# A change to a kernel

A Trainium2 kernel in Tile for eight cores. Each change is traced through the code before it is run; then its result is given, and at the end why.

## The inputs

From the reference program:

~~~python
D_MODEL = 1024
BATCH = 1
SEQ = 512
DEPTH = 2
N_META = 16
CHUNK = 64
SUB = 16
RET_HEADS = 4
RET_DK = 128
RET_DV = 128
GLA_HEADS = 4
GLA_DK = 64
GLA_DV = 128
GLA_GATE_RANK = 16
GLA_TAU = 16.0
D_FF = 2816
CONV_W = 3
ROPE_BASE = 10000.0
EPS = 1e-6
RET_QK = RET_HEADS * RET_DK
RET_V = RET_HEADS * RET_DV
GLA_QK = GLA_HEADS * GLA_DK
GLA_V = GLA_HEADS * GLA_DV
D_MIX = RET_V + GLA_V
IN_SPLITS = (RET_QK, RET_QK, RET_V, RET_V, GLA_QK, GLA_QK, GLA_V, GLA_V, GLA_GATE_RANK)
IN_WIDTH = 2 * RET_QK + 2 * RET_V + 2 * GLA_QK + 2 * GLA_V + GLA_GATE_RANK
kernel_name = "hybrid_retention_gla_convffn"
_drawn_inputs = setup_float32
def setup_float32(seed: int = 0) -> dict:
    key = jax.random.key(0)
    ks = jax.random.split(key, 18)
    nrm = lambda k, shape, s: jax.random.normal(k, shape, jnp.float32) * s
    gain = lambda k, shape: 1.0 + 0.02 * jax.random.normal(k, shape, jnp.float32)
    return {
        "x": nrm(ks[0], (BATCH, SEQ, D_MODEL), 1.0),
        "meta_tokens": nrm(ks[1], (N_META, D_MODEL), 1.0),
        "pre_mix_norm": gain(ks[2], (DEPTH, D_MODEL)),
        "w_in": nrm(ks[3], (DEPTH, D_MODEL, IN_WIDTH), D_MODEL ** -0.5),
        "gla_gate_w2": nrm(ks[4], (DEPTH, GLA_GATE_RANK, GLA_QK), GLA_GATE_RANK ** -0.5),
        "gla_gate_b": nrm(ks[5], (DEPTH, GLA_QK), 0.1),
        "ret_norm_w": gain(ks[6], (DEPTH, RET_V)),
        "gla_norm_w": gain(ks[7], (DEPTH, GLA_V)),
        "w_out": nrm(ks[8], (DEPTH, D_MIX, D_MODEL), D_MIX ** -0.5),
        "post_mix_norm": gain(ks[9], (DEPTH, D_MODEL)),
        "pre_ffn_norm": gain(ks[10], (DEPTH, D_MODEL)),
        "ffn_up": nrm(ks[11], (DEPTH, D_MODEL, 2 * D_FF), D_MODEL ** -0.5),
        "ffn_conv_w": nrm(ks[12], (DEPTH, CONV_W, 2 * D_FF), CONV_W ** -0.5),
        "ffn_conv_b": nrm(ks[13], (DEPTH, 2 * D_FF), 0.02),
        "ffn_down": nrm(ks[14], (DEPTH, D_FF, D_MODEL), D_FF ** -0.5),
        "post_ffn_norm": gain(ks[15], (DEPTH, D_MODEL)),
    }
def setup_float32(seed=0):
    import zlib
    import numpy as np
    out = dict(_drawn_inputs(seed))
    spreads = {}
    factors = {'ret_norm_w': 2.885, 'gla_norm_w': 3.08, 'post_ffn_norm': 2.822}
    for name, (base, spread) in spreads.items():
        noise = np.random.default_rng([zlib.crc32(name.encode()), seed]).standard_normal(out[name].shape)
        drawn = base * np.exp(spread * noise) if base else spread * noise
        out[name] = __import__('jax').numpy.asarray(drawn.astype(out[name].dtype))
    for name, factor in factors.items():
        out[name] = (out[name] * factor).astype(out[name].dtype)
    return out
def setup_inputs():
    return {k: jnp.asarray(v).astype(jnp.bfloat16) for k, v in setup_float32(0).items()}
~~~

## The kernel

This version passes the check below. Parts that the changes do not touch are left out, as marked.

~~~python
import numpy as np
import ml_dtypes
from concourse import mybir
import concourse.bass as bass
BF = mybir.dt.bfloat16
F32 = mybir.dt.float32
ACT = mybir.ActivationFunctionType
ALU = mybir.AluOpType
GROUPS = [list(range(8))]
D = 1024
L = 528
DFF = 2816
FT = [128, 128, 96]
EPS = 1e-6
def input_shard_spec():
    s = ("core_a", "core_b", "hbm")
    return {"x": (None, s, None), "meta_tokens": (s, None)}
def _tables():
    bf = ml_dtypes.bfloat16
    ident = np.eye(128, dtype=np.float32)
    perm = np.zeros((128, 128), np.float32)
    for m in range(128):
        perm[(m + 64) % 128, m] = 1.0
# ... lines 24 to 30 stand in the diff
    c, s = np.cos(ang), np.sin(ang)
    rope = np.zeros((8, 128, 2 * L), np.float32)
    scal = np.zeros((8, 128, 4), np.float32)
    zb = np.zeros((8, 2, 128), np.float32)
    for core in range(8):
        if core < 4:
            rope[core, :64, :L] = c
            rope[core, 64:, :L] = c
            rope[core, :64, L:] = -s
            rope[core, 64:, L:] = s
# ... lines 41 to 44 left out
            z0 = np.log(g16 / (1.0 - g16))
            hi = np.float32(np.float32(z0).astype(bf))
            zb[core, 0, :] = hi
            zb[core, 1, :] = z0 - hi
        else:
            rope[core, :, :L] = 1.0
            scal[core, :64, 0] = 64.0 ** -0.5
            scal[core, :, 2] = 1.0
    return common, rope.astype(bf), scal, zb.astype(bf)
def kernel(tc, ins, outs):
    nc = tc.nc
    out = outs[0]
    common, rope, scal, zb = _tables()
    t_common = nc.inline_tensor(common, name="t_common")
    t_rope = nc.inline_tensor(rope, name="t_rope")
    t_scal = nc.inline_tensor(scal, name="t_scal")
    t_zb = nc.inline_tensor(zb, name="t_zb")
# ... lines 62 to 64 left out
    q_off = nc.s_assert_within(pid * 128 + f * 1792 - f * pid * 64, 0, 2304, skip_runtime_bounds_check_because="pid in range(8)")
    k_off = nc.s_assert_within(pid * 128 + 512 + f * 1536 - f * pid * 64, 0, 2560, skip_runtime_bounds_check_because="pid in range(8)")
    v_off = nc.s_assert_within(pid * 128 + 1024 + f * 1024, 0, 2944, skip_runtime_bounds_check_because="pid in range(8)")
    g_off = nc.s_assert_within(pid * 128 + 1536 + f * 1024, 0, 3456, skip_runtime_bounds_check_because="pid in range(8)")
    h64 = nc.s_assert_within(h * 64, 0, 192, skip_runtime_bounds_check_because="pid in range(8)")
    h128 = nc.s_assert_within(h * 128, 0, 384, skip_runtime_bounds_check_because="pid in range(8)")
    f_off = nc.s_assert_within(pid * 352, 0, 2464, skip_runtime_bounds_check_because="pid in range(8)")
    p1 = nc.s_assert_within(pid, 0, 7, skip_runtime_bounds_check_because="pid in range(8)")
    import contextlib
# ... lines 74 to 149 stand in the diff
        nc.vector.memset(gah[:], 0.0)
        nc.vector.memset(gah[32:34, :], 1.0)
        A2 = cp.tile([128, 4, 128], BF, name="A2")
# ... lines 153 to 159 stand in the diff
            for k in range(8):
                nc.tensor.transpose(xT[:, k, :], xt[:, 128 * k:128 * k + 128], ident[0:66, 0:66])
            nc.vector.tensor_copy(hT[:], xT[:])
# ... lines 163 to 181 stand in the diff
            return col8.unsqueeze(2).to_broadcast([128, 8, 66])
        def rstd(pp, sqt, scale):
            ms = pp.tile([128, 66], F32, name="ms")
# ... lines 185 to 194 stand in the diff
            sq = sp.tile([128, 8, 66], BF, name="sq")
            nc.scalar.activation(sq[:], hT[:], ACT.Square)
            r = rstd(pp, sq, 1.0 / D)
# ... lines 198 to 204 stand in the diff
                for j in range(2):
                    incs.append(cc.remote_dma_broadcast_einops(
                        evs[j][:], hn[:, 4 * j:4 * j + 4], remote_sem=cc.sems[j], repeat="R p k f -> S p R k f"))
                for j in range(2):
                    cc.wait_inc(cc.sems[j], incs[j], acquire=[evs[j][:]])
            return evs
        def residual(pp, y, wcol):
            sq = sp.tile([128, 8, 66], BF, name="sq")
            nc.scalar.activation(sq[:], y, ACT.Square)
            yw = sp.tile([128, 8, 66], F32, name="yw")
            nc.vector.tensor_mul(yw[:], y, bw(wcol))
            r = rstd(pp, sq, 1.0 / D)
            t = sp.tile([128, 8, 66], F32, name="yt")
            nc.vector.tensor_mul(t[:], yw[:], bk(r[:]))
            nc.vector.tensor_add(hT[:], hT[:], t[:])
        def x8(ap):
            return ap[:, 16:L].rearrange("p (c j) -> p c j", j=64)
        def m8(ap):
            return ap[:, 0:16].rearrange("p (c j) -> p c j", j=2)
        def evk(evs, k):
            return evs[k // 4][:, :, k % 4, :]
        def proj(pp, evs, w, col, m, tag):
            t = pp.tile([128, 8, 128], F32, name=tag, tag="pj")
            for hh in range(2):
                for k in range(8):
                    nc.tensor.matmul(t[0:m, 4 * hh:4 * hh + 4, 0:66], w[:, k, col:col + m],
# ... lines 231 to 237 stand in the diff
                    t = pp.tile([128, 2, 512], F32, name=tag, tag="pj")
                    for hh in range(2):
                        nc.tensor.matmul(t[0:m, hh, 0:264], lhsT, rhs[:, 264 * hh:264 * hh + 264], start=True, stop=True)
                    return t[0:m, :, 0:264]
                def l2(ap):
                    return ap.rearrange("p (a b) -> p a b", a=2)
# ... lines 244 to 272 stand in the diff
                mc = mp.tile([128, 8, 8, 2], BF, name="mc")
                for jj in range(2):
                    nc.gpsimd.tensor_copy(mc[:, 4 * jj:4 * jj + 4], evs[jj][:, :, :, 0:2].rearrange("p r k t -> p k r t"))
                for k in range(8):
# ... lines 277 to 351 stand in the diff
                    i, j = c // 2, c % 2
                    for a in range(4):
# ... lines 354 to 364 stand in the diff
                                         mask[ps_, :].unsqueeze(1).to_broadcast([64, 4, 64]))
                am = mp.tile([16, 16], BF, name="am")
                nc.vector.tensor_mul(am[:], at[0:16, 4, 0:16], mask[0:16, 0:16])
# ... lines 368 to 374 stand in the diff
                    nc.scalar.copy(Sb[:], S[:])
                    sts.append(Sb)
                    if c == 7:
                        break
                    i, j = c // 2, c % 2
                    kv = p1b.tile([128, 128], F32, name="kv", tag="s1")
                    nc.tensor.matmul(kv[:], ktb[64 * j:64 * j + 64, i, :], vb[64 * j:64 * j + 64, i, :], start=True, stop=True)
# ... lines 382 to 394 stand in the diff
                nc.scalar.activation(sq[:], of, ACT.Square)
                ms = pp.tile([128, 2, 512], F32, name="oms", tag="pj")
# ... lines 397 to 411 stand in the diff
                cc.wait_inc(cc.sems[0], inc, acquire=[mr[:]])
            with tc.psum_pool(name=f"po{l}", bufs=1) as pp:
                y = pp.tile([128, 8, 128], F32, name="y")
                for m in range(8):
                    for k in range(8):
                        nc.tensor.matmul(y[:, m, 0:66], wo[:, k, 128 * m:128 * m + 128], mr[:, k, :], start=(k == 0), stop=(k == 7))
# ... lines 418 to 478 stand in the diff
~~~

## The check

Each version is built for the chip and then run in the instruction-level simulator with its race detector on. The run must end, and the outputs must be finite and agree with the reference within bounds. A version can fail by a data race, a semaphore race, a deadlock, NaN or inf, wrong values, a read of memory that it has not written, or a refusal by the build. The simulator fills memory that was never written with NaN and refuses most reads of bytes that still belong to an earlier tile. Tile gives a tile its slot at its first write; tiles of one tag take their slots in the order in which the code first writes them, while other ready work may be reordered; a deadlock over slots is found when the kernel is built.

## Change 1, to the kernel above

~~~diff
--- before.py
+++ after.py
@@ -24,7 +24,27 @@
     mask = np.zeros((128, 64), np.float32)
     for p in range(128):
         mask[p, (p % 64):] = 1.0
-    common = np.concatenate([ident, perm, mask], axis=1).astype(bf)
+    j = np.arange(64)[:, None]
+    cols = []
+    for t in range(64):
+        cols.append((j <= t).astype(np.float32) - (j <= 16 * (t // 16) + 7))
+    for a in range(4):
+        for t in range(16 * (a + 1)):
+            cols.append((j <= 16 * a + 7).astype(np.float32) - (j <= t))
+    for t in range(64):
+        cols.append((j <= 63).astype(np.float32) - (j <= t))
+    for t in range(64):
+        cols.append((j <= t).astype(np.float32))
+    mx = np.concatenate(cols, axis=1)
+    mx = np.concatenate([mx, mx], axis=0)
+    jm = np.arange(128)[:, None]
+    cols = [(jm <= t).astype(np.float32) - (jm <= 7) for t in range(16)]
+    cols += [(jm <= 7).astype(np.float32) - (jm <= t) for t in range(16)]
+    cols += [(jm <= 15).astype(np.float32) - (jm <= t) for t in range(16)]
+    mm = np.concatenate(cols, axis=1)
+    mm[16:] = 0.0
+    sel = np.concatenate([(jm < 64).astype(np.float32), (jm >= 64).astype(np.float32)], axis=1)
+    common = np.concatenate([ident, perm, mask, mx, mm, sel], axis=1).astype(bf)
     half = 64
     inv = (10000.0 ** (-np.arange(half, dtype=np.float32) / half)).astype(np.float32)
     ang = np.arange(L, dtype=np.float32)[None, :] * inv[:, None]
@@ -74,76 +94,97 @@
     with contextlib.ExitStack() as es:
         cp = es.enter_context(tc.sbuf_pool(name="const", bufs=1))
         wp = es.enter_context(tc.sbuf_pool(name="wts", bufs=2))
-        wd = es.enter_context(tc.sbuf_pool(name="wdn", bufs=1))
         rp = es.enter_context(tc.sbuf_pool(name="row", bufs=1))
         mp = es.enter_context(tc.sbuf_pool(name="mix", bufs=1))
         sp = es.enter_context(tc.sbuf_pool(name="small", bufs=1))
         ap = es.enter_context(tc.sbuf_pool(name="xch", bufs=1))
+        def dep(a, b, cls):
+            tc.add_manual_dep(a.ins, b.ins.name, mybir.DependencyInfo(cls, mybir.DependencyReason.DATA), reason="order")
+        NOSYNC, SYNC = mybir.DependencyClass.NoSync, mybir.DependencyClass.Sync
+        tab = {"cur": None, "acts": []}
+        def preload(name):
+            p = nc.scalar.preload_act_table_set(name)
+            for a in tab["acts"]:
+                dep(p, a, NOSYNC)
+            tab["cur"], tab["acts"] = p, []
+        def act(*a, **kw):
+            r = nc.scalar.activation(*a, **kw)
+            if tab["cur"] is not None:
+                dep(r, tab["cur"], NOSYNC)
+            tab["acts"].append(r)
+            return r
         xt = cp.tile([66, D], BF, name="xt")
+        nc.sync.dma_start(xt[2:66, :], ins["x"][0, :, :])
         nc.sync.dma_start(xt[0:2, :], ins["meta_tokens"][:, :])
-        nc.sync.dma_start(xt[2:66, :], ins["x"][0, :, :])
-        com = cp.tile([128, 320], BF, name="com")
-        nc.sync.dma_start(com[:], t_common[:, :])
+        com = cp.tile([128, 722], BF, name="com")
+        nc.scalar.dma_start(com[:], t_common[:, :])
         ident, perm, mask = com[:, 0:128], com[:, 128:256], com[:, 256:320]
+        mx, mm, sel = com[:, 320:672], com[:, 672:720], com[:, 720:722]
         vrow = cp.tile([64, 128], BF, name="vrow")
         for i, nm in enumerate(("pre_mix_norm", "post_mix_norm", "pre_ffn_norm", "post_ffn_norm")):
             nc.scalar.dma_start(vrow[16 * i:16 * i + 16, :], ins[nm][:, :].rearrange("l (k p) -> (l k) p", p=128))
-        rp_t = cp.tile([128, 2 * L], BF, name="rope")
-        nc.scalar.dma_start(rp_t[:], t_rope[bass.ds(p1, 1), :, :].rearrange("o p c -> (o p) c"))
         sc = cp.tile([128, 4], F32, name="scal")
         nc.scalar.dma_start(sc[:], t_scal[bass.ds(p1, 1), :, :].rearrange("o p c -> (o p) c"))
-        crow = cp.tile([60, 128], BF, name="crow")
+        preload("natural_log_exp_and_others")
+        crow = cp.tile([52, 128], BF, name="crow")
         nc.vector.memset(crow[:], 0.0)
-        wtiles = []
-        for l in range(2):
+        w2l = cp.tile([34, 2, 128], BF, name="w2l")
+        nc.vector.memset(w2l[:], 0.0)
+        zbt = cp.tile([34, 128], BF, name="zbt")
+        nc.vector.memset(zbt[:], 0.0)
+        nc.gpsimd.dma_start(w2l[0:16, :, 0:64], ins["gla_gate_w2"][:, :, bass.ds(h64, 64)].rearrange("l r c -> r l c"))
+        nc.gpsimd.dma_start(w2l[32:33, :, 0:64], ins["gla_gate_b"][:, bass.ds(h64, 64)].unsqueeze(0))
+        nc.gpsimd.dma_start(zbt[32:34, :], t_zb[bass.ds(p1, 1), :, :].rearrange("o p c -> (o p) c"))
+        rp_t = cp.tile([128, 2 * L], BF, name="rope")
+        wtiles = [{}, {}]
+        def gated(ins_, gate):
+            if gate is not None:
+                dep(ins_, gate, SYNC)
+        def load_wi(l, gate=None):
             wi = wp.tile([128, 8, 528], BF, name="wi")
             win = ins["w_in"]
+            gated(nc.sync.dma_start(wi[:, :, 512:528], win[l, :, 3584:3600].rearrange("(k p) c -> p k c", p=128)), gate)
             for j, off in enumerate((q_off, k_off, v_off, g_off)):
-                nc.sync.dma_start(wi[:, :, 128 * j:128 * j + 128],
-                                  win[l, :, bass.ds(off, 128)].rearrange("(k p) c -> p k c", p=128))
-            nc.sync.dma_start(wi[:, :, 512:528], win[l, :, 3584:3600].rearrange("(k p) c -> p k c", p=128))
-            w2 = wp.tile([34, 128], BF, name="w2")
-            nc.vector.memset(w2[:], 0.0)
-            w2l = wp.tile([34, 128], BF, name="w2l")
-            nc.vector.memset(w2l[:], 0.0)
-            nc.scalar.dma_start(w2l[0:16, 0:64], ins["gla_gate_w2"][l, :, bass.ds(h64, 64)])
-            nc.scalar.dma_start(w2l[32:33, 0:64], ins["gla_gate_b"][l:l + 1, bass.ds(h64, 64)])
-            zbt = wp.tile([34, 128], BF, name="zbt")
-            nc.vector.memset(zbt[:], 0.0)
-            nc.scalar.dma_start(zbt[32:34, :], t_zb[bass.ds(p1, 1), :, :].rearrange("o p c -> (o p) c"))
-            nc.vector.scalar_tensor_tensor(w2[:], w2l[:], sc[0:34, 2:3], zbt[:], ALU.mult, ALU.add)
-            if l == 0:
-                r = 0
-                for ll in range(2):
-                    for a in range(2):
-                        o1 = f_off + a * DFF
-                        for w in range(4):
-                            src = ins["ffn_conv_w"][ll, w:w + 1, :] if w < 3 else ins["ffn_conv_b"][ll:ll + 1, :]
-                            nc.scalar.dma_start(crow[r:r + 2, :], src[:, bass.ds(o1, 256)].rearrange("o (i p) -> (o i) p", p=128))
-                            nc.scalar.dma_start(crow[r + 2:r + 3, 0:96], src[:, bass.ds(o1 + 256, 96)])
-                            r += 3
-                for ll in range(2):
-                    nc.scalar.dma_start(crow[48 + ll:49 + ll, :], ins["ret_norm_w"][ll:ll + 1, bass.ds(h128, 128)])
-                    nc.scalar.dma_start(crow[50 + ll:51 + ll, :], ins["gla_norm_w"][ll:ll + 1, bass.ds(h128, 128)])
-            wo = wd.tile([128, 8, D], BF, name="wo")
-            nc.sync.dma_start(wo[:], ins["w_out"][l, :, :].rearrange("(k p) c -> p k c", p=128))
+                gated(nc.sync.dma_start(wi[:, :, 128 * j:128 * j + 128],
+                                        win[l, :, bass.ds(off, 128)].rearrange("(k p) c -> p k c", p=128)), gate)
+            wtiles[l]["wi"] = wi
+        def load_wo(l, gate=None):
+            wo = wp.tile([128, 8, D], BF, name="wo")
+            for j in range(4):
+                gated(nc.sync.dma_start(wo[:, 2 * j:2 * j + 2, :],
+                                        ins["w_out"][l, 256 * j:256 * j + 256, :].rearrange("(k p) c -> p k c", p=128)), gate)
+            wtiles[l]["wo"] = wo
+        def load_ffn(l, gate=None):
             up = wp.tile([128, 8, 704], BF, name="up")
             for a in range(2):
-                nc.sync.dma_start(up[:, :, 352 * a:352 * a + 352],
-                                  ins["ffn_up"][l, :, bass.ds(f_off + a * DFF, 352)].rearrange("(k p) c -> p k c", p=128))
-            dn = wd.tile([128, 8, 3, D], BF, name="dn")
-            dsrc = ins["ffn_down"][l, :, :].rearrange("(r x) c -> x r c", x=352)
-            for i in range(3):
-                nc.sync.dma_start(dn[0:FT[i], :, i, :], dsrc[128 * i:128 * i + FT[i], :, :])
-            wtiles.append((wi, w2, wo, up, dn))
+                for kh_ in range(2):
+                    gated(nc.sync.dma_start(up[:, 4 * kh_:4 * kh_ + 4, 352 * a:352 * a + 352],
+                                            ins["ffn_up"][l, 512 * kh_:512 * kh_ + 512, bass.ds(f_off + a * DFF, 352)]
+                                            .rearrange("(k p) c -> p k c", p=128)), gate)
+            dn = wp.tile([128, 3, D], BF, name="dn")
+            dsrc = ins["ffn_down"]
+            gated(nc.sync.dma_start(dn[:, 0:2, :], dsrc[l, bass.ds(f_off, 256), :].rearrange("(i p) c -> p i c", p=128)), gate)
+            gated(nc.sync.dma_start(dn[0:96, 2, :], dsrc[l, bass.ds(f_off + 256, 96), :]), gate)
+            wtiles[l]["up"], wtiles[l]["dn"] = up, dn
+        load_wi(0)
+        nc.sync.dma_start(rp_t[:], t_rope[bass.ds(p1, 1), :, :].rearrange("o p c -> (o p) c"))
+        cw = ins["ffn_conv_w"][:, :, :].rearrange("l w (a f) -> l a w f", a=2)
+        cbs = ins["ffn_conv_b"][:, :].rearrange("l (a f) -> l a f", a=2)
+        for l in range(2):
+            for a in range(2):
+                r = 6 * (2 * l + a)
+                nc.gpsimd.dma_start(crow[r:r + 6, :], cw[l, a, :, bass.ds(f_off, 256)].rearrange("w (i p) -> w i p", p=128))
+                r = 24 + 3 * (2 * l + a)
+                nc.gpsimd.dma_start(crow[r:r + 3, 0:96], cw[l, a, :, bass.ds(f_off + 256, 96)])
+        for l in range(2):
+            nc.gpsimd.dma_start(crow[36 + 4 * l:40 + 4 * l, :], cbs[l, :, bass.ds(f_off, 256)].rearrange("a (i p) -> a i p", p=128))
+            nc.gpsimd.dma_start(crow[44 + 2 * l:46 + 2 * l, 0:96], cbs[l, :, bass.ds(f_off + 256, 96)])
+        nc.gpsimd.dma_start(crow[48:50, :], ins["ret_norm_w"][:, bass.ds(h128, 128)])
+        nc.gpsimd.dma_start(crow[50:52, :], ins["gla_norm_w"][:, bass.ds(h128, 128)])
         ones = cp.tile([128, 128], BF, name="ones")
         nc.vector.memset(ones[:], 1.0)
-        zer = cp.tile([128, 512], BF, name="zer")
-        nc.gpsimd.memset(zer[:], 0.0)
-        smask = cp.tile([128, L], F32, name="smask")
-        nc.gpsimd.memset(smask[:], 1.0)
-        nc.gpsimd.memset(smask[:, 0:1], 0.0)
-        nc.gpsimd.memset(smask[:, 16:L].rearrange("p (c j) -> p c j", j=64)[:, :, 0:1], 0.0)
+        zer = cp.tile([128, 320], BF, name="zer")
+        nc.vector.memset(zer[:], 0.0)
         epst = cp.tile([128, 1], F32, name="epst")
         nc.vector.memset(epst[:], EPS)
         gah = cp.tile([34, L], BF, name="gah")
@@ -153,7 +194,7 @@
         nc.vector.memset(A2[:], 0.0)
         hT = rp.tile([128, 8, 66], F32, name="hT")
         nv = cp.tile([128, 64], F32, name="nv")
-        cv = cp.tile([128, 60], F32, name="cv")
+        cv = cp.tile([128, 52], F32, name="cv")
         hw_ = cp.tile([128, 2], F32, name="hnw")
         with tc.psum_pool(name="ps0", bufs=1) as pp:
             xT = pp.tile([128, 8, 66], BF, name="xT")
@@ -163,19 +204,30 @@
             vT = pp.tile([128, 64], BF, name="vT")
             nc.tensor.transpose(vT[:], vrow[:], ident[0:64, 0:64])
             nc.vector.tensor_copy(nv[:], vT[:])
-            cT = pp.tile([128, 60], BF, name="cT")
-            nc.tensor.transpose(cT[:], crow[:], ident[0:60, 0:60])
-            nc.vector.tensor_copy(cv[:], cT[:])
-        hd = sp.tile([128, 2], F32, name="hd")
-        nc.vector.tensor_sub(hd[:], cv[:, 48:50], cv[:, 50:52])
-        nc.vector.scalar_tensor_tensor(hw_[:], hd[:], sc[:, 1:2], cv[:, 50:52], ALU.mult, ALU.add)
-        for l in range(2):
-            wi = wtiles[l][0]
+        def late_setup():
+            with tc.psum_pool(name="ps1", bufs=1) as pp:
+                cT = pp.tile([128, 52], BF, name="cT")
+                nc.tensor.transpose(cT[:], crow[:], ident[0:52, 0:52])
+                nc.vector.tensor_copy(cv[:], cT[:])
+            hd = sp.tile([128, 2], F32, name="hd")
+            nc.vector.tensor_sub(hd[:], cv[:, 48:50], cv[:, 50:52])
+            nc.vector.scalar_tensor_tensor(hw_[:], hd[:], sc[:, 1:2], cv[:, 50:52], ALU.mult, ALU.add)
+        def prep(l):
+            w2 = cp.tile([34, 128], BF, name=f"w2_{l}")
+            nc.vector.scalar_tensor_tensor(w2[:], w2l[:, l, :], sc[0:34, 2:3], zbt[:], ALU.mult, ALU.add)
+            wtiles[l]["w2"] = w2
+            wi = wtiles[l]["wi"]
             rs = sp.tile([128, 8], F32, name="rs")
             nc.vector.reduce_sum(rs[:], wi[:, :, 256:384], axis=mybir.AxisListType.X)
             rs2 = sp.tile([128, 8], F32, name="rs2")
             nc.vector.tensor_scalar(rs2[:], rs[:], sc[:, 1:2], 1.0 / 128.0, ALU.mult, ALU.mult)
             nc.vector.tensor_sub(wi[:, :, 256:384], wi[:, :, 256:384], rs2[:].unsqueeze(2).to_broadcast([128, 8, 128]))
+        def conv_col(l, a, w, i):
+            if w < 3:
+                c = 6 * (2 * l + a) + 2 * w + i if i < 2 else 24 + 3 * (2 * l + a) + w
+            else:
+                c = 36 + 4 * l + 2 * a + i if i < 2 else 44 + 2 * l + a
+            return cv[0:FT[i], c:c + 1]
         def bk(ap66):
             return ap66.unsqueeze(1).to_broadcast([128, 8, 66])
         def bw(col8):
@@ -185,10 +237,11 @@
             for k in range(8):
                 nc.tensor.matmul(ms[:], ones[:], sqt[:, k, :], start=(k == 0), stop=(k == 7))
             ln = sp.tile([128, 66], F32, name="lnr")
-            nc.scalar.activation(ln[:], ms[:], ACT.Ln, bias=epst[:], scale=scale)
+            act(ln[:], ms[:], ACT.Ln, bias=epst[:], scale=scale)
             r = sp.tile([128, 66], F32, name="rr")
-            nc.scalar.activation(r[:], ln[:], ACT.Exp, scale=-0.5)
+            act(r[:], ln[:], ACT.Exp, scale=-0.5)
             return r
+        last = {}
         def norm_send(pp, wcol):
             hwt = sp.tile([128, 8, 66], F32, name="hwt")
             nc.vector.tensor_mul(hwt[:], hT[:], bw(wcol))
@@ -198,7 +251,7 @@
             hn = sp.tile([128, 8, 66], BF, name="hn")
             evs = [ap.tile([128, 8, 4, 66], BF, name=f"ev{j}") for j in range(2)]
             for j in range(2):
-                nc.vector.tensor_mul(hn[:, 4 * j:4 * j + 4], hwt[:, 4 * j:4 * j + 4],
+                last["hn"] = nc.vector.tensor_mul(hn[:, 4 * j:4 * j + 4], hwt[:, 4 * j:4 * j + 4],
                                      r[:].unsqueeze(1).to_broadcast([128, 4, 66]))
             with tc.collective(replica_groups=GROUPS, shared_outs=[e[:] for e in evs], sems=2) as cc:
                 incs = []
@@ -231,7 +284,8 @@
                                      evk(evs, k)[:, 4 * hh:4 * hh + 4, :], start=(k == 0), stop=(k == 7))
             return t
         def mixer(l, evs):
-            wi, w2, wo, _, _ = wtiles[l]
+            W = wtiles[l]
+            wi, w2, wo = W["wi"], W["w2"], W["wo"]
             mrg = mp.tile([128, 8, 66], BF, name="mrg")
             with tc.psum_pool(name=f"pm{l}", bufs=2) as pp, tc.psum_pool(name=f"pn{l}", bufs=4) as p1b:
                 def lin2(tag, lhsT, rhs, m=128):
@@ -244,29 +298,66 @@
                 ga = proj(pp, evs, wi, 512, 16, "ga")
                 nc.scalar.copy(x8(gah[0:16]), ga[0:16, :, 2:66])
                 nc.scalar.copy(m8(gah[0:16]), ga[0:16, :, 0:2])
-                z = lin2("z", w2[:], gah[:])
-                az = mp.tile([128, L], F32, name="az")
-                nc.scalar.activation(l2(az[:]), z, ACT.Abs)
-                tz = mp.tile([128, L], F32, name="tz")
-                nc.vector.tensor_scalar(l2(tz[:]), z, 0.0, -144.0, ALU.min, ALU.max)
-                nc.scalar.activation(az[:], az[:], ACT.Exp, scale=-1.0)
-                nc.scalar.activation(az[:], az[:], ACT.Ln, bias=1.0)
-                nc.vector.tensor_sub(tz[:], tz[:], az[:])
-                cum = mp.tile([128, L], F32, name="cum")
-                nc.vector.tensor_tensor_scan(cum[:], smask[:], tz[:], 0.0, ALU.mult, ALU.add)
                 q = proj(pp, evs, wi, 0, 128, "q")
                 qb = mp.tile([128, L], BF, name="qb")
                 nc.scalar.copy(x8(qb[:]), q[:, :, 2:66])
                 nc.scalar.copy(m8(qb[:]), q[:, :, 0:2])
+                zt = pp.tile([128, 8, 128], F32, name="zt", tag="pj")
+                for i in range(5):
+                    lo_ = 16 + 128 * i if i < 4 else 0
+                    nc.tensor.matmul(zt[:, i, :], gah[:, lo_:lo_ + 128], w2[:], start=True, stop=True)
+                z = zt[:, 0:5, :]
+                az = mp.tile([128, 5, 128], F32, name="az")
+                nc.scalar.activation(az[:], z, ACT.Abs)
+                tz = mp.tile([128, 5, 128], F32, name="tz")
+                nc.vector.tensor_scalar(tz[:], z, 0.0, -144.0, ALU.min, ALU.max)
+                act(az[:], az[:], ACT.Exp, scale=-1.0)
+                act(az[:], az[:], ACT.Ln, bias=1.0)
+                la = mp.tile([128, 5, 128], F32, name="la")
+                nc.vector.tensor_sub(la[:], tz[:], az[:])
+                lhi = mp.tile([128, 5, 128], BF, name="lhi")
+                nc.scalar.copy(lhi[:], la[:])
+                llo = mp.tile([128, 5, 128], BF, name="llo")
+                nc.vector.tensor_sub(llo[:], la[:], lhi[:])
                 kk = proj(pp, evs, wi, 128, 128, "k")
                 kb = mp.tile([128, L], BF, name="kb")
                 nc.scalar.mul(x8(kb[:]), kk[:, :, 2:66], sc[:, 0:1])
                 nc.scalar.mul(m8(kb[:]), kk[:, :, 0:2], sc[:, 0:1])
+                def rope_(src, tag):
+                    t1 = mp.tile([128, L], BF, name="t1" + tag)
+                    nc.gpsimd.tensor_mul(t1[:], src[:], rp_t[:, 0:L])
+                    rps = lin2(tag, perm, src[:])
+                    t2 = mp.tile([128, L], BF, name="t2" + tag)
+                    nc.vector.tensor_mul(l2(t2[:]), rps, l2(rp_t[:, L:2 * L]))
+                    r = mp.tile([128, L], BF, name="r" + tag)
+                    nc.vector.tensor_add(r[:], t1[:], t2[:])
+                    return r
+                qr = rope_(qb, "rq")
+                kr = rope_(kb, "rk")
+                ee = mp.tile([128, 8, 352], BF, name="ee")
+                for c in range(8):
+                    i, rows = c // 2, slice(64 * (c % 2), 64 * (c % 2) + 64)
+                    X = p1b.tile([128, 352], F32, name="X", tag="s1")
+                    nc.tensor.matmul(X[:], lhi[rows, i, :], mx[rows, :], start=True, stop=False)
+                    nc.tensor.matmul(X[:], llo[rows, i, :], mx[rows, :], start=False, stop=True)
+                    act(ee[:, c, :], X[:], ACT.Exp, scale=1.0 / 16)
+                Xm = p1b.tile([128, 64], F32, name="Xm", tag="s1")
+                nc.tensor.matmul(Xm[:, 0:48], lhi[0:16, 4, :], mm[0:16, :], start=True, stop=False)
+                nc.tensor.matmul(Xm[:, 0:48], llo[0:16, 4, :], mm[0:16, :], start=False, stop=True)
+                em = mp.tile([128, 48], BF, name="em")
+                act(em[:], Xm[:, 0:48], ACT.Exp, scale=1.0 / 16)
+                Xd = p1b.tile([128, 8], F32, name="Xd", tag="s1")
+                for i in range(4):
+                    nc.tensor.matmul(Xd[:, 2 * i:2 * i + 2], lhi[:, i, :], sel, start=True, stop=False)
+                    nc.tensor.matmul(Xd[:, 2 * i:2 * i + 2], llo[:, i, :], sel, start=False, stop=True)
+                dec = mp.tile([128, 8], F32, name="dec")
+                act(dec[:], Xd[:], ACT.Exp, scale=1.0 / 16)
                 v = p1b.tile([128, 4, 128], F32, name="v", tag="s1")
-                for c in range(8):
+                for i in range(4):
                     for k in range(8):
-                        nc.tensor.matmul(v[64 * (c % 2):64 * (c % 2) + 64, c // 2, :], evk(evs, k)[:, c, 2:66], wi[:, k, 256:384],
-                                         start=(k == 0), stop=(k == 7))
+                        for j in range(2):
+                            nc.tensor.matmul(v[64 * j:64 * j + 64, i, :], evk(evs, k)[:, 2 * i + j, 2:66], wi[:, k, 256:384],
+                                             start=(k == 0), stop=(k == 7))
                 vb = mp.tile([128, 4, 128], BF, name="vb")
                 nc.scalar.copy(vb[:], v[:])
                 vm = p1b.tile([128, 128], F32, name="vm", tag="s1")
@@ -277,75 +368,36 @@
                     nc.tensor.matmul(vm[0:16, :], mc[:, k].rearrange("p r t -> p (r t)"), wi[:, k, 256:384], start=(k == 0), stop=(k == 7))
                 vmb = mp.tile([16, 128], BF, name="vmb")
                 nc.scalar.copy(vmb[:], vm[0:16, :])
-                def rope_(src, tag):
-                    rps = lin2(tag, perm, src[:])
-                    t1 = mp.tile([128, L], BF, name="t1" + tag)
-                    nc.vector.tensor_mul(t1[:], src[:], rp_t[:, 0:L])
-                    t2 = mp.tile([128, L], BF, name="t2" + tag)
-                    nc.vector.tensor_mul(l2(t2[:]), rps, l2(rp_t[:, L:2 * L]))
-                    r = mp.tile([128, L], BF, name="r" + tag)
-                    nc.vector.tensor_add(r[:], t1[:], t2[:])
-                    return r
-                qr = rope_(qb, "rq")
-                kr = rope_(kb, "rk")
-                g = proj(pp, evs, wi, 384, 128, "g")
-                gc = mp.tile([128, L], BF, name="gc")
-                nc.vector.tensor_scalar_max(x8(gc[:]), g[:, :, 2:66], -80.0)
-                nc.vector.tensor_scalar_max(m8(gc[:]), g[:, :, 0:2], -80.0)
-                ge = mp.tile([128, L], F32, name="ge")
-                nc.scalar.activation(ge[:], gc[:], ACT.Exp, scale=-1.0)
-                nc.scalar.activation(ge[:], ge[:], ACT.Ln, bias=1.0)
-                gs = mp.tile([128, L], BF, name="gs")
-                nc.scalar.activation(gs[:], ge[:], ACT.Exp, scale=-1.0)
-                gsw = mp.tile([128, L], BF, name="gsw")
-                nc.vector.scalar_tensor_tensor(gsw[:], gc[:], hw_[:, l:l + 1], gs[:], ALU.mult, ALU.mult)
-                cb = cum[:].rearrange("p (s j) -> p s j", j=16)
-                cx = x8(cum[:])
-                e = mp.tile([128, L], F32, name="e_q")
-                nc.vector.tensor_sub(e[:].rearrange("p (s j) -> p s j", j=16), cb, cb[:, :, 7:8].to_broadcast([128, 33, 16]))
-                eb = mp.tile([128, L], BF, name="eb_q")
-                nc.scalar.activation(eb[:], e[:], ACT.Exp, scale=1.0 / 16)
-                qh = mp.tile([128, L], BF, name="qh")
-                nc.vector.tensor_mul(qh[:], qr[:], eb[:])
-                ek = mp.tile([128, 16 + 1280], F32, name="ek")
-                ekx = ek[:, 16:].rearrange("p (c w) -> p c w", w=160)
-                nc.vector.tensor_sub(ek[:, 0:16], cum[:, 7:8].to_broadcast([128, 16]), cum[:, 0:16])
+                qh = mp.tile([128, 8, 64], BF, name="qh")
+                kh = mp.tile([128, 8, 160], BF, name="kh")
+                kt = mp.tile([128, L], BF, name="kt")
+                qt = mp.tile([128, 8, 64], BF, name="qt")
+                qm = mp.tile([128, 16], BF, name="qm")
+                km = mp.tile([128, 16], BF, name="km")
+                nc.vector.tensor_mul(km[:], kr[:, 0:16], em[:, 16:32])
+                nc.vector.tensor_mul(qm[:], qr[:, 0:16], em[:, 0:16])
+                nc.vector.tensor_mul(kt[:, 0:16], kr[:, 0:16], em[:, 32:48])
                 offs = [0, 16, 48, 96]
-                for a in range(4):
-                    w = 16 * (a + 1)
-                    nc.vector.tensor_sub(ekx[:, :, offs[a]:offs[a] + w],
-                                         cx[:, :, 16 * a + 7:16 * a + 8].to_broadcast([128, 8, w]), cx[:, :, 0:w])
-                ekb = mp.tile([128, 16 + 1280], BF, name="ekb")
-                nc.scalar.activation(ekb[:], ek[:], ACT.Exp, scale=1.0 / 16)
-                kh = mp.tile([128, 16 + 1280], BF, name="kh")
-                khx = kh[:, 16:].rearrange("p (c w) -> p c w", w=160)
-                ekbx = ekb[:, 16:].rearrange("p (c w) -> p c w", w=160)
-                nc.vector.tensor_mul(kh[:, 0:16], ekb[:, 0:16], kr[:, 0:16])
-                for a in range(4):
-                    w = 16 * (a + 1)
-                    nc.vector.tensor_mul(khx[:, :, offs[a]:offs[a] + w], ekbx[:, :, offs[a]:offs[a] + w], x8(kr[:])[:, :, 0:w])
-                el = mp.tile([128, L], F32, name="el")
-                nc.vector.tensor_sub(el[:, 0:16], cum[:, 15:16].to_broadcast([128, 16]), cum[:, 0:16])
-                nc.vector.tensor_sub(x8(el[:]), cx[:, :, 63:64].to_broadcast([128, 8, 64]), cx)
-                elb = mp.tile([128, L], BF, name="elb")
-                nc.scalar.activation(elb[:], el[:], ACT.Exp, scale=1.0 / 16)
-                kt = mp.tile([128, L], BF, name="kt")
-                nc.vector.tensor_mul(kt[:], elb[:], kr[:])
-                eqi = mp.tile([128, L], BF, name="eqi")
-                nc.scalar.activation(eqi[:], cum[:], ACT.Exp, scale=1.0 / 16)
-                qt = mp.tile([128, L], BF, name="qt")
-                nc.vector.tensor_mul(qt[:], eqi[:], qr[:])
-                dec = mp.tile([128, 8], F32, name="dec")
-                nc.scalar.activation(dec[:], cx[:, :, 63], ACT.Exp, scale=1.0 / 16)
-                ktp = p1b.tile([128, 4, 128], BF, name="ktp", tag="s1")
-                for i in range(4):
-                    nc.tensor.transpose(ktp[:, i, :], kt[:, 16 + 128 * i:16 + 128 * i + 128], ident)
-                ktb = mp.tile([128, 4, 128], BF, name="ktb")
-                nc.scalar.copy(ktb[:], ktp[:])
+                for hf in range(2):
+                    cs = slice(4 * hf, 4 * hf + 4)
+                    nc.gpsimd.tensor_mul(x8(kt[:])[:, cs], x8(kr[:])[:, cs], ee[:, cs, 224:288])
+                    for a in range(4):
+                        w = 16 * (a + 1)
+                        nc.vector.tensor_mul(kh[:, cs, offs[a]:offs[a] + w], x8(kr[:])[:, cs, 0:w],
+                                             ee[:, cs, 64 + offs[a]:64 + offs[a] + w])
+                    nc.vector.tensor_mul(qh[:, cs], x8(qr[:])[:, cs], ee[:, cs, 0:64])
+                    nc.vector.tensor_mul(qt[:, cs], x8(qr[:])[:, cs], ee[:, cs, 288:352])
                 ktm = p1b.tile([128, 128], BF, name="ktm", tag="s1")
                 nc.tensor.transpose(ktm[0:16, :], kt[:, 0:16], ident)
                 ktmb = mp.tile([16, 128], BF, name="ktmb")
                 nc.scalar.copy(ktmb[:], ktm[0:16, :])
+                ktb = mp.tile([128, 4, 128], BF, name="ktb")
+                for hf in range(2):
+                    ktp = p1b.tile([128, 2, 128], BF, name="ktp", tag="s1")
+                    for ii in range(2):
+                        i = 2 * hf + ii
+                        nc.tensor.transpose(ktp[:, ii, :], kt[:, 16 + 128 * i:16 + 128 * i + 128], ident)
+                    nc.scalar.copy(ktb[:, 2 * hf:2 * hf + 2, :], ktp[:])
                 at = p1b.tile([128, 5, 64], F32, name="at", tag="s1")
                 nc.tensor.matmul(at[:].rearrange("p a b -> p (a b)"), zer[:, 0:128], zer[:, 0:320], start=True, stop=True)
                 for c in range(8):
@@ -354,11 +406,11 @@
                         for hf in range(2):
                             n = 16 * a + 8 * (hf + 1)
                             t0 = 16 * a + 8 * hf
-                            nc.tensor.matmul(at[64 * j:64 * j + n, i, t0:t0 + 8], khx[:, c, offs[a]:offs[a] + n],
-                                             x8(qh[:])[:, c, t0:t0 + 8], start=True, stop=True)
+                            nc.tensor.matmul(at[64 * j:64 * j + n, i, t0:t0 + 8], kh[:, c, offs[a]:offs[a] + n],
+                                             qh[:, c, t0:t0 + 8], start=True, stop=True)
                 for hf in range(2):
                     n = 8 * (hf + 1)
-                    nc.tensor.matmul(at[0:n, 4, 8 * hf:8 * hf + 8], kh[:, 0:n], qh[:, 8 * hf:8 * hf + 8], start=True, stop=True)
+                    nc.tensor.matmul(at[0:n, 4, 8 * hf:8 * hf + 8], km[:, 0:n], qm[:, 8 * hf:8 * hf + 8], start=True, stop=True)
                 for j in range(2):
                     ps_ = slice(64 * j, 64 * j + 64)
                     nc.vector.tensor_mul(A2[ps_, :, 64 * j:64 * j + 64], at[ps_, 0:4, :],
@@ -368,7 +420,7 @@
                 sts = []
                 kvm = p1b.tile([128, 128], F32, name="kvm", tag="s1")
                 nc.tensor.matmul(kvm[:], ktmb[:], vmb[:], start=True, stop=True)
-                S = sp.tile([128, 128], F32, name="S", tag=f"S{len(sts) % 2}")
+                S = sp.tile([128, 128], F32, name="S", tag="S0")
                 nc.vector.tensor_copy(S[:], kvm[:])
                 for c in range(8):
                     Sb = mp.tile([128, 128], BF, name=f"Sb{c}")
@@ -382,13 +434,23 @@
                     S2 = sp.tile([128, 128], F32, name="S", tag=f"S{len(sts) % 2}")
                     nc.vector.scalar_tensor_tensor(S2[:], S[:], dec[:, c:c + 1], kv[:], ALU.mult, ALU.add)
                     S = S2
+                g = proj(pp, evs, wi, 384, 128, "g")
+                gc = mp.tile([128, L], BF, name="gc")
+                nc.vector.tensor_scalar_max(x8(gc[:]), g[:, :, 2:66], -80.0)
+                nc.vector.tensor_scalar_max(m8(gc[:]), g[:, :, 0:2], -80.0)
+                ge = mp.tile([128, L], F32, name="ge")
+                act(ge[:], gc[:], ACT.Exp, scale=-1.0)
+                act(ge[:], ge[:], ACT.Ln, bias=1.0)
+                gs = mp.tile([128, L], BF, name="gs")
+                act(gs[:], ge[:], ACT.Exp, scale=-1.0)
+                gsw = mp.tile([128, L], BF, name="gsw")
+                nc.gpsimd.tensor_mul(gsw[:], gc[:], gs[:])
                 o = pp.tile([128, 2, 512], F32, name="o", tag="pj")
                 for i in range(4):
                     nc.tensor.matmul(o[:, 0, 128 * i:128 * i + 128], vb[:, i, :], A2[:, i, :], start=True, stop=False)
                     for j in range(2):
                         c = 2 * i + j
-                        nc.tensor.matmul(o[:, 0, 64 * c:64 * c + 64], sts[c][:], qt[:, 16 + 64 * c:16 + 64 * c + 64],
-                                         start=False, stop=(j == 1))
+                        nc.tensor.matmul(o[:, 0, 64 * c:64 * c + 64], sts[c][:], qt[:, c, :], start=False, stop=(j == 1))
                 nc.tensor.matmul(o[:, 1, 0:16], vmb[:], am[:], start=True, stop=True)
                 of = o[:].rearrange("p a b -> p (a b)")[:, 0:L]
                 sq = mp.tile([128, L], BF, name="osq")
@@ -397,15 +459,17 @@
                 nc.tensor.matmul(ms[:, 0, :], ones[:], sq[:, 0:512], start=True, stop=True)
                 nc.tensor.matmul(ms[:, 1, 0:16], ones[:], sq[:, 512:L], start=True, stop=True)
                 msf = ms[:].rearrange("p a b -> p (a b)")[:, 0:L]
-                ln = mp.tile([128, L], F32, name="oln")
-                nc.scalar.activation(ln[:], msf, ACT.Ln, bias=epst[:], scale=1.0 / 128)
+                ln = mp.tile([128, L], F32, name="oln", tag="ge")
+                act(ln[:], msf, ACT.Ln, bias=epst[:], scale=1.0 / 128)
                 r = mp.tile([128, L], BF, name="orr")
-                nc.scalar.activation(r[:], ln[:], ACT.Exp, scale=-0.5)
+                act(r[:], ln[:], ACT.Exp, scale=-0.5)
                 gr = mp.tile([128, L], BF, name="gr")
                 nc.vector.tensor_mul(gr[:, 16:L], r[:, 0:512], gsw[:, 16:L])
                 nc.vector.tensor_mul(gr[:, 0:16], r[:, 512:L], gsw[:, 0:16])
-                nc.vector.tensor_mul(mrg[:, :, 2:66], of[:, 0:512].rearrange("p (c j) -> p c j", j=64), x8(gr[:]))
-                nc.vector.tensor_mul(mrg[:, :, 0:2], of[:, 512:L].rearrange("p (c j) -> p c j", j=2), m8(gr[:]))
+                nc.vector.scalar_tensor_tensor(mrg[:, :, 2:66], of[:, 0:512].rearrange("p (c j) -> p c j", j=64), hw_[:, l:l + 1],
+                                               x8(gr[:]), ALU.mult, ALU.mult)
+                nc.vector.scalar_tensor_tensor(mrg[:, :, 0:2], of[:, 512:L].rearrange("p (c j) -> p c j", j=2), hw_[:, l:l + 1],
+                                               m8(gr[:]), ALU.mult, ALU.mult)
             mr = ap.tile([128, 8, 66], BF, name="mr")
             with tc.collective(replica_groups=GROUPS, shared_outs=[mr[:]], sems=1) as cc:
                 inc = cc.remote_dma_broadcast_einops(mr[:], mrg[:], remote_sem=cc.sems[0], rearrange="R p S f -> S p R f")
@@ -418,61 +482,89 @@
                 residual(pp, y[:, :, 0:66], nv[:, 16 + 8 * l:24 + 8 * l])
                 return norm_send(pp, nv[:, 32 + 8 * l:40 + 8 * l])
         def ffn(l, evs):
-            _, _, _, up, dn = wtiles[l]
-            rcv = []
+            up, dn = wtiles[l]["up"], wtiles[l]["dn"]
+            preload("gelu_apprx_tanh_and_others")
+            acts = []
+            part = mp.tile([128, 8, 8, 66], BF, name="part")
             with tc.psum_pool(name=f"pf{l}", bufs=4) as pp:
                 for i in range(3):
                     m = FT[i]
                     cs = []
                     for a in range(2):
                         u = proj(pp, evs, up, 352 * a + 128 * i, m, "u")
-                        ub = mp.tile([128, 2 + L], BF, name=f"ub{(2 * i + a) % 3}")
+                        ub = mp.tile([128, 2 + L], BF, name=f"ub{(2 * i + a) % 3}", tag=["qb", "kb", "t1rq"][(2 * i + a) % 3])
                         nc.gpsimd.memset(ub[0:m, 0:2], 0.0)
                         nc.scalar.copy(x8(ub[0:m, 2:]), u[0:m, :, 2:66])
                         nc.scalar.copy(m8(ub[0:m, 2:]), u[0:m, :, 0:2])
-                        r0 = 24 * l + 12 * a + i
                         c0 = mp.tile([128, L], F32, name=f"c0{(2 * i + a) % 3}", tag=["az", "tz", "ge"][(2 * i + a) % 3])
-                        nc.scalar.activation(c0[0:m], ub[0:m, 2:], ACT.Identity, bias=cv[0:m, r0 + 9:r0 + 10], scale=cv[0:m, r0 + 6:r0 + 7])
-                        nc.vector.scalar_tensor_tensor(c0[0:m], ub[0:m, 1:1 + L], cv[0:m, r0 + 3:r0 + 4], c0[0:m], ALU.mult, ALU.add)
-                        c1 = mp.tile([128, L], BF if a else F32, name=f"c1{a}{i % 2}", tag=["e_q", "el", "gr", "orr"][2 * a + i % 2])
-                        nc.vector.scalar_tensor_tensor(c1[0:m], ub[0:m, 0:L], cv[0:m, r0:r0 + 1], c0[0:m], ALU.mult, ALU.add)
+                        nc.scalar.activation(c0[0:m], ub[0:m, 2:], ACT.Identity, bias=conv_col(l, a, 3, i), scale=conv_col(l, a, 2, i))
+                        nc.vector.scalar_tensor_tensor(c0[0:m], ub[0:m, 1:1 + L], conv_col(l, a, 1, i), c0[0:m], ALU.mult, ALU.add)
+                        c1 = mp.tile([128, L], BF if a else F32, name=f"c1{a}{i % 2}", tag=["la", "c1x", "gr", "orr"][2 * a + i % 2])
+                        nc.vector.scalar_tensor_tensor(c1[0:m], ub[0:m, 0:L], conv_col(l, a, 0, i), c0[0:m], ALU.mult, ALU.add)
                         cs.append(c1)
                     ge = mp.tile([128, L], BF, name=f"gel{i % 2}", tag=["gc", "gs"][i % 2])
-                    nc.scalar.activation(ge[0:m], cs[0][0:m], ACT.Gelu_apprx_tanh)
-                    act = mp.tile([128, 8, 66], BF, name=f"act{i}")
-                    nc.vector.tensor_mul(act[0:m, :, 2:66], x8(ge[0:m]), x8(cs[1][0:m]))
-                    nc.vector.tensor_mul(act[0:m, :, 0:2], m8(ge[0:m]), m8(cs[1][0:m]))
-                    rc = ap.tile([128, 8, 66], BF, name=f"rc{i}")
-                    with tc.collective(replica_groups=GROUPS, shared_outs=[rc[0:m]], sems=1) as cc:
-                        inc = cc.remote_dma_broadcast_einops(rc[0:m], act[0:m], remote_sem=cc.sems[0], rearrange="R p S f -> S p R f")
-                        cc.wait_inc(cc.sems[0], inc, acquire=[rc[0:m]])
-                    rcv.append(rc)
+                    act(ge[0:m], cs[0][0:m], ACT.Gelu_apprx_tanh)
+                    at_ = mp.tile([128, 8, 66], BF, name=f"act{i}")
+                    nc.vector.tensor_mul(at_[0:m, :, 2:66], x8(ge[0:m]), x8(cs[1][0:m]))
+                    nc.vector.tensor_mul(at_[0:m, :, 0:2], m8(ge[0:m]), m8(cs[1][0:m]))
+                    acts.append(at_)
+                preload("natural_log_exp_and_others")
+                rcv = [ap.tile([128, 8, 2, 66], BF, name=f"rc{j}") for j in range(4)]
+                with tc.collective(replica_groups=GROUPS, shared_outs=[t[:] for t in rcv], sems=4) as cc:
+                    incs = []
+                    for m in range(8):
+                        yp = pp.tile([128, 8, 128], F32, name="yp", tag="u")
+                        for hh in range(2):
+                            for i in range(3):
+                                nc.tensor.matmul(yp[:, 4 * hh:4 * hh + 4, 0:66], dn[0:FT[i], i, 128 * m:128 * m + 128],
+                                                 acts[i][0:FT[i], 4 * hh:4 * hh + 4, :], start=(i == 0), stop=(i == 2))
+                        if m % 2:
+                            nc.vector.tensor_copy(part[:, m], yp[:, :, 0:66])
+                            incs.append(cc.remote_dma_broadcast_einops(
+                                rcv[m // 2][:], part[:, m - 1:m + 1], remote_sem=cc.sems[m // 2],
+                                rearrange="R p m S f -> S p R m f"))
+                        else:
+                            nc.scalar.copy(part[:, m], yp[:, :, 0:66])
+                    for j in range(4):
+                        cc.wait_inc(cc.sems[j], incs[j], acquire=[rcv[j][:]])
             with tc.psum_pool(name=f"pd{l}", bufs=1) as pp:
                 y = pp.tile([128, 8, 128], F32, name="yd")
-                for m in range(8):
-                    n = 0
-                    for i in range(3):
-                        for r in range(8):
-                            nc.tensor.matmul(y[:, m, 0:66], dn[0:FT[i], r, i, 128 * m:128 * m + 128], rcv[i][0:FT[i], r, :],
-                                             start=(n == 0), stop=(n == 23))
-                            n += 1
+                for j in range(4):
+                    for r in range(8):
+                        nc.tensor.matmul(y[:, 2 * j:2 * j + 2, 0:66], ident, rcv[j][:, r], start=(r == 0), stop=(r == 7))
                 residual(pp, y[:, :, 0:66], nv[:, 48 + 8 * l:56 + 8 * l])
                 if l == 0:
                     return norm_send(pp, nv[:, 8:16])
                 hb = sp.tile([128, 8, 64], BF, name="hb")
                 nc.vector.tensor_copy(hb[:], hT[:, :, 2:66])
-                fo = pp.tile([64, 8, 128], BF, name="fo")
-                for k in range(8):
-                    nc.tensor.transpose(fo[:, k, :], hb[:, k, :], ident)
-                fs = mp.tile([64, D], BF, name="fs")
-                nc.vector.tensor_copy(fs[:], fo[:].rearrange("p a b -> p (a b)"))
-                fin = wd.tile([64, 8, D], BF, name="fin", tag="wo")
-                with tc.collective(replica_groups=GROUPS, shared_outs=[fin[:]], sems=1) as cc:
-                    inc = cc.remote_dma_broadcast_einops(fin[:], fs[:], remote_sem=cc.sems[0], repeat="R p f -> S p R f")
-                    cc.wait_inc(cc.sems[0], inc, acquire=[fin[:]])
-                nc.sync.dma_start(out[0, :, :].rearrange("(r p) f -> p r f", p=64), fin[:])
+                fins = [wp.tile([64, 8, 512], BF, name=f"fin{j}", tag=("wo", "up")[j]) for j in range(2)]
+                with tc.collective(replica_groups=GROUPS, shared_outs=[t[:] for t in fins], sems=2) as cc:
+                    incs = []
+                    for j in range(2):
+                        fo = pp.tile([64, 4, 128], BF, name=f"fo{j}")
+                        for k in range(4):
+                            nc.tensor.transpose(fo[:, k, :], hb[:, 4 * j + k, :], ident)
+                        fs = mp.tile([64, 512], BF, name=f"fs{j}")
+                        nc.scalar.copy(fs[:], fo[:].rearrange("p a b -> p (a b)"))
+                        incs.append(cc.remote_dma_broadcast_einops(fins[j][:], fs[:], remote_sem=cc.sems[j], repeat="R p f -> S p R f"))
+                    for j in range(2):
+                        cc.wait_inc(cc.sems[j], incs[j], acquire=[fins[j][:]])
+                for j in range(2):
+                    nc.sync.dma_start(out[0, :, 512 * j:512 * j + 512].rearrange("(r p) f -> p r f", p=64), fins[j][:])
         with tc.psum_pool(name="psn", bufs=1) as pp:
             evs = norm_send(pp, nv[:, 0:8])
-        for l in range(2):
-            evs = mixer(l, evs)
-            evs = ffn(l, evs)
+        g0 = last["hn"]
+        late_setup()
+        load_wo(0, g0)
+        load_ffn(0, g0)
+        load_wi(1, g0)
+        prep(0)
+        evs = mixer(0, evs)
+        g1 = last["hn"]
+        load_wo(1, g1)
+        prep(1)
+        evs = ffn(0, evs)
+        g2 = last["hn"]
+        load_ffn(1, g2)
+        evs = mixer(1, evs)
+        ffn(1, evs)
~~~

### Trace

1. The hunks, in order.
- Tables: `common` grows by `mx` (352 columns), `mm` (48) and `sel` (2).
- Setup: pool `wdn` goes. `wo` and `dn` move to `wts` (bufs=2). `com` becomes 722 wide, `crow` shrinks to 52 rows, and the loads become functions gated by `dep(..., SYNC)`.
- ps0: the `crow` transpose moves to `late_setup` (pool `ps1`), and `prep` builds `w2_{l}`.
- `rstd` and `norm_send`: `act` adds NoSync edges, and `last["hn"]` records the multiply.
- Mixer: the cumulative scan becomes matmuls against `mx`, `mm` and `sel`, with tiles X, Xm and Xd on tag "s1". kh, qh and qt are reshaped, and the g projection moves later.
- ffn: the down projection runs before the exchange. `yp` is tagged "u", `part` and `rc3` are new, `rc0..2` change shape, and there are four semaphores.
- Output: two `fin` halves, two semaphores. Driver: gated loads.

2. Table widths. 64 + (16+32+48+64 = 160) + 64 + 64 = 352, and 320 + 352 = 672. `mm` is 48, reaching 720, and `sel` takes 720:722. The slices match `com`. The X columns are 0:64 for qh, 64:224 for kh, 224:288 for kt and 288:352 for qt. The reads `ee[:, cs, 64 + offs[a]:...]`, 224:288 and 288:352 agree.

3. Are the cumulative sums fed from the right rows? `zt` block i uses `gah[:, lo_:lo_+128]`, with lo_ = 16, 144, 272, 400. The last slice ends at 528 = L. Block 4 reads 0:128, of which `lhi[0:16, 4, :]` uses the sixteen meta positions. Chunk c = 3 reads block 1, rows 64:128, and `mx` is duplicated on those rows, so both operands start at partition 64. `w2` is written in `prep(l)`, called before `mixer(l)`. The values line up.

4. Mixer PSUM. "pj" takes 2 x 4096 B = 4 banks, and "s1" takes 4 slots of one bank: X is 1408 B, v 2048 B, `at` 1280 B. Together that is 8 of 8 banks. `zt` spans two banks, with blocks 0–3 filling 2048 B and block 4 in the next bank, so no matmul crosses a bank.

5. Does interleaving j inside k damage the groups in `v`? j = 0 writes partitions 0–63 and j = 1 writes 64–127. The Trainium skill's PSUM page makes a start clear written bits per bank and 32-partition quadrant, so the two open groups use separate quadrants. For i = 1 the start clears bits over finished data and leaves the bytes alone. Both groups survive.

6. Setup reads. `cv` is now written in `late_setup`, which precedes `mixer(0,...)` and `ffn(0,...)` in code. Column map: the tap rows use 6(2l+a)+2w+i, reaching 23. The 96-wide taps use 24..35, the biases 36..43, the 96-wide biases 44..47 and the norm weights 48..51. `conv_col` uses the same numbers. One point stays open: `crow[r:r + 6, :]` has shape [6, 128], while its source is rearranged to `w i p`, [3, 2, 128]. Element counts and order match. Whether the builder takes differing ranks is not stated on any printed line.

7. SBUF. `wts` now holds 8448 + 16384 + 11264 + 6144 = 42240 B twice, 84480 B. Before, `wdn` alone held 16384 + 49152 = 65536 B, beside about 40 KB in `wts`. Weights shrink by roughly 20 KB, against new or larger tiles such as `part` (8448 B), `ee` (5632 B) and four `rc` tiles of 2112 B. No growth here points at the limit. Each `fin` is 8 x 512 x 2 = 8192 B, below the `wo` and `up` slot sizes.

8. ffn PSUM. The pool is `tc.psum_pool(name=f"pf{l}", bufs=4)`. The first allocation is through `proj(pp, evs, up, 352 * a + 128 * i, m, "u")`. Does that give tag "u"? The body of `proj` reads `t = pp.tile([128, 8, 128], F32, name=tag, tag="pj")`. The argument "u" becomes the name only, while the tag is the constant "pj". Could the diff have altered that line? The offset is +53 at the hunk starting at 198 and still +53 at the one starting at 231, and no hunk in between covers the line. It stands as printed.

9. Count the pool. "pj" has tile size 8 x 128 x 4 = 4096 B, two banks, with four slots: 16384 B, which is 8 banks. The PSUM page of the Trainium skill gives 8 banks of 2 KiB per partition, so this tag alone fills PSUM. Before the change it was the only tag in that pool, and the total came to exactly 8.

10. The new line is `yp = pp.tile([128, 8, 128], F32, name="yp", tag="u")` in the same pool. Slots are shared among tiles of one tag, and "u" differs from "pj". It therefore gets its own four slots of 4096 B, another 8 banks. The pool then asks for 32768 B against 16384 B. Even one "u" slot would find no bank left. Could the "pj" slots be returned first? All tiles sit in one `with` block, which closes only after the `wait_inc` loop, so both tags belong to one open pool. Nothing closes the suspicion: the pool cannot be placed.

11. The rest of ffn. `part[:, m - 1:m + 1]` is sent after both its halves are written, m = 1, 3, 5, 7 pairing with semaphores 0..3. Each semaphore has one increment source and one wait, and the increments appended at odd m give four entries for j = 0..3. The summing matmuls write `y[:, 2*j:2*j+2, 0:66]`; j = 0, 1 share bank 0 but run one after another, so a later start clears only the bits of a finished sum. Pool `pd` needs 2 (yd) + 1 (ms) + 2 (fo0, fo1) = 5 banks.

12. Name check. The former ffn local `act` would hide the helper `act`, but it is now `at_`, so `act(ge[0:m], ...)` reaches the helper. The aliased conv tags "qb", "kb", "t1rq", "la", "gr" and "orr" each hold at least the bytes wanted: `ub` is 1060 B against 1056 B, and a tag is sized to its largest tile.

13. Weighing. The table, column and written-bit questions close on the lines quoted, and the rank mismatch in step 6 stays open, though it too would surface at build. The count in steps 8–10 holds on every schedule and is met before anything runs: two tags of four two-bank slots in one PSUM pool with eight banks. The forecast is that the build refuses pool `pf0` for lack of PSUM space.

Verdict before the run: the build refuses it (chance of passing: 5 in 100).

### Result

The version was refused by the build.

~~~text
ValueError: Not enough space for pool "pf0" with 32 kb per partition, max_allocated=0 in MemoryType.PSUM. There was 8 banks left
Pool allocated at kernel.py:559
~~~

## Trying a fix

Steps 8 to 10 found it: in `pf0`, "pj" from `proj` and "u" from `yp` each take four slots of 4096 B, the message's 32 kb against 8 banks left. `yp` has to share the tag that `proj` really uses, "pj", keeping four buffers.

~~~diff
--- before.py
+++ after.py
@@ -514,5 +514,5 @@
                     incs = []
                     for m in range(8):
-                        yp = pp.tile([128, 8, 128], F32, name="yp", tag="u")
+                        yp = pp.tile([128, 8, 128], F32, name="yp", tag="pj")
                         for hh in range(2):
                             for i in range(3):
~~~

With one tag left, `pf0` and `pf1` take 16 KiB, exactly 8 banks. The `yp` tiles have the same shape as the projections and reuse their slots after the copies that read them, which do not wait for the exchange inside this pool, so no slot cycle arises. Pool `pd` needs 5 banks. The remaining risk lies in what the refusal hid: the activation-table edges, the exchange inside the PSUM pool, and numerical bounds with bf16 partial sums. Chance of passing: 80 in 100.

The patched version passed the check.

The run confirms that sharing the slots of "pj" cures the fault, and that nothing the refusal hid fails the check; the patched version was not run on a chip. No part of the change is given up and no order is added beyond slot reuse. By the sizes, `bufs=2` on the pool would also fit both tags, with fewer projection buffers; no run tested that. The setup and mixer hunks were not tested alone.

## Why change 1 failed

The rule is that, in one pool and without `offset=`, tiles of one tag share `bufs` slots and different tags do not. The PSUM capacity comes from the Trainium skill's PSUM page. Before the change, the projection tiles were the only ones in that pool, so one full set of slots fitted exactly.

On a chip. The build refuses this version, so no program exists and nothing reaches a chip.

The trace in hindsight. The forecast was right, and steps 8 to 10 decided it. The doubt left open in step 6, the source of `crow[r:r + 6, :]` with one dimension more than its destination, is settled: the patched version keeps that line and passes. Step 8 rested on hunk offsets for an unchanged `proj` line; that line is printed in the kernel, and the run agrees. Step 7 formed no SBUF total, and the patched version leaves the SBUF tiles as they were and is built. Step 11 gives each semaphore one increment source, which is true only of the call in the code: each of the eight senders adds 2 to every receiver's semaphore, 16 in all. The forecast did not turn on it.

To carry over. When a change adds a PSUM tile that is meant to reuse a helper's slots, read the tag the helper really passes to `tile()`, not its argument, and add up slots times banks over every tag of every PSUM pool open at the same time against 8 banks.
